# A change to a kernel

A Trainium2 kernel in Tile. Each change is traced through the code before it is run; then its result is given, and at the end why.

## The inputs

From the reference program:

~~~python
D_MODEL = 1024
BATCH = 1
SEQ = 512
DEPTH = 1
GRID_W = 64
CTX_LEN = 256
D_MIX = D_MODEL
D_POOL = D_MIX // 2
POOL_WINDOWS = (2, 4, 8, 16)
POOL_GW = D_POOL // len(POOL_WINDOWS)
D_ATTN = D_MIX - D_POOL
NA_HEADS = 8
NA_HEAD_DIM = D_ATTN // NA_HEADS
NA_KH_MAX = 8
NA_KW = 16
D_IN = D_POOL + 3 * D_ATTN
PEER_HEADS = 8
PEER_NKEYS = 128
PEER_N_EXPERTS = PEER_NKEYS * PEER_NKEYS
PEER_TOPK = 16
PEER_DKEY = 256
PEER_TOKEN_BLOCK = 128
N_MOD = 6
EPS = 1e-6
kernel_name = 'hybrid_pool_natten_peer_dit_layer'
_drawn_inputs = setup_inputs
def setup_inputs(seed: int = 0) -> dict:
    key = jax.random.key(seed)
    ks = jax.random.split(key, 18)
    f32 = jnp.float32
    D = D_MODEL
    def nrm(k, shape, s):
        return jax.random.normal(k, shape, f32) * s
    return {
        'x': nrm(ks[0], (BATCH, SEQ, D), 1.0),
        'c': nrm(ks[1], (BATCH, D), 1.0),
        'ctx': nrm(ks[2], (BATCH, CTX_LEN, D), 1.0),
        'c_ctx': nrm(ks[3], (D,), 1.0),
        'ada_w': nrm(ks[4], (DEPTH, D, N_MOD * D), 0.5 * D ** -0.5),
        'ada_b': nrm(ks[5], (DEPTH, N_MOD * D), 0.01),
        'norm1_g': 1.0 + nrm(ks[6], (DEPTH, D), 0.05),
        'w_in': nrm(ks[7], (DEPTH, D, D_IN), D ** -0.5),
        'pool_w': nrm(ks[8], (DEPTH, len(POOL_WINDOWS), POOL_GW, POOL_GW), POOL_GW ** -0.5),
        'pool_scale': 1.0 + nrm(ks[9], (DEPTH, D_POOL), 0.1),
        'na_rpb': nrm(ks[10], (DEPTH, NA_HEADS, 2 * NA_KH_MAX - 1, 2 * NA_KW - 1), 0.2),
        'w_out': nrm(ks[11], (DEPTH, D_MIX, D), D_MIX ** -0.5),
        'norm2_g': 1.0 + nrm(ks[12], (DEPTH, D), 0.05),
        'peer_wq': nrm(ks[13], (DEPTH, D, PEER_HEADS * PEER_DKEY), D ** -0.5),
        'peer_keys': nrm(ks[14], (DEPTH, PEER_HEADS, 2, PEER_NKEYS, PEER_DKEY // 2), (PEER_DKEY // 2) ** -0.5),
        'peer_u': nrm(ks[15], (DEPTH, PEER_N_EXPERTS, D), D ** -0.5),
        'peer_v': nrm(ks[16], (DEPTH, PEER_N_EXPERTS, D), 0.5),
        'final_g': 1.0 + nrm(ks[17], (D,), 0.05),
    }
def setup_inputs(seed=0):
    import zlib
    import numpy as np
    out = dict(_drawn_inputs(seed))
    spreads = {}
    factors = {'ctx': 2.667, 'ada_b': 4.277, 'norm1_g': 4.156, 'na_rpb': 8.0, 'norm2_g': 2.827}
    for name, (base, spread) in spreads.items():
        noise = np.random.default_rng([zlib.crc32(name.encode()), seed]).standard_normal(out[name].shape)
        drawn = base * np.exp(spread * noise) if base else spread * noise
        out[name] = jnp.asarray(drawn.astype(out[name].dtype))
    for name, factor in factors.items():
        out[name] = (out[name] * factor).astype(out[name].dtype)
    return out
~~~

## The kernel

This version passes the check below.

~~~python
from contextlib import ExitStack
import concourse.bass as bass
import concourse.tile as tile
from concourse import mybir
F32 = mybir.dt.float32
F32R = mybir.dt.float32r
BF = mybir.dt.bfloat16
F16 = mybir.dt.float16
I32 = mybir.dt.int32
U32 = mybir.dt.uint32
AF = mybir.ActivationFunctionType
OP = mybir.AluOpType
AX = mybir.AxisListType
P = 128
D = 1024
KC = D // P
SEQ = 512
CTX = 256
H = 8
NK = 128
TOPK = 16
EPS = 1e-6
NEG = -1e30
TD = 384
NAHEAD = 48
AH0 = 28
TW = 32
NTB = TD // TW
TB = 16
GSCALE = 32768.0
WCH = 4
SIZES = [16 // (a + 1) for a in range(16)]
STARTS = [sum(SIZES[:a]) for a in range(16)]
NCAND = sum(SIZES)
WINDOWS = (2, 4, 8, 16)
def build(tc, A, out, taps=None):
    nc = tc.nc
    es = ExitStack()
    with es:
        _build(tc, nc, es, A, out, taps or {})
def _build(tc, nc, es, A, out, taps):
    PS = bass.MemoryType.PSUM
    persist = es.enter_context(tc.tile_pool(name="persist", bufs=1))
    stream = es.enter_context(tc.tile_pool(name="stream", bufs=1))
    dram = es.enter_context(tc.tile_pool(name="dram", bufs=1, space=bass.MemoryType.DRAM))
    ps1 = es.enter_context(tc.tile_pool(name="ps1", bufs=2, space=PS))
    def tap(name, ap):
        if name in taps:
            nc.sync.dma_start(taps[name], ap)
    act = nc.scalar.activation
    def mm3(o, lh, ll, rh, rl, start, stop):
        nc.tensor.matmul(o, lh, rh, start=start, stop=False)
        nc.tensor.matmul(o, lh, rl, start=False, stop=False)
        nc.tensor.matmul(o, ll, rh, start=False, stop=stop)
    def split(x, hi, lo):
        act(hi, x, AF.Copy)
        nc.vector.tensor_sub(lo, x, hi.bitcast(F32))
    dma_engines = [nc.sync]
    def load_raw(src, eng=None):
        t = stream.tile([P, KC, 256], F32, tag="raw", name="raw", bufs=3)
        (eng or nc.sync).dma_start(t, src)
        return t
    def load_split(src):
        t = load_raw(src)
        hi = stream.tile([P, KC, 256], F32R, tag="whi", name="whi", bufs=2)
        lo = stream.tile([P, KC, 256], F32R, tag="wlo", name="wlo", bufs=2)
        split(t, hi, lo)
        return hi, lo
    identf = persist.tile([P, P], F32, name="identf")
    nc.sync.dma_start(identf, A["ident"])
    small = persist.tile([P, 68], F32, name="small")
    nc.sync.dma_start(small, A["small"])
    g1T, g2T, psc, adab = small[:, 0:8], small[:, 8:16], small[:, 16:20], small[:, 20:68]
    edge = persist.tile([P, 64], F32, name="edge")
    nc.sync.dma_start(edge, A["edge"])
    mhalf = persist.tile([P, 8], F32, name="mhalf")
    nc.vector.memset(mhalf, -0.5)
    xq = [persist.tile([P, D], F32, name=f"xq{t}") for t in range(4)]
    modT = persist.tile([P, 48, 2], F32, name="modT")
    front = ExitStack()
    fp = front.enter_context(tc.tile_pool(name="front", bufs=1))
    psf = front.enter_context(tc.tile_pool(name="psf", bufs=2, space=PS))
    ccr = fp.tile([P, 16], F32, name="ccr")
    nc.sync.dma_start(ccr, A["cc"])
    cc = persist.tile([P, KC, 2], F32, name="cc")
    ccf = cc.rearrange("p k c -> p (k c)")
    et = fp.tile([P, 16], F32, name="et")
    act(et, ccr, AF.Exp, scale=-1.0)
    nc.vector.tensor_scalar_add(et, et, 1.0)
    nc.vector.reciprocal(et, et)
    nc.vector.tensor_mul(ccf, ccr, et)
    ones = persist.tile([P, P], F32, name="ones")
    nc.vector.memset(ones, 1.0)
    def load_ada(c, kp):
        t = stream.tile([P, 2, D], F32, tag="raw", name="awr", bufs=3)
        nc.sync.dma_start(t, A["ada"][c, kp])
        return t
    def ada_pe(c):
        pts = [ps1.tile([P, 512], F32, tag="p1", name="pada") for _ in range(2)]
        for kp in range(4):
            w = load_ada(c, kp)
            for j in range(2):
                k = 2 * kp + j
                for n in range(2):
                    nc.tensor.matmul(pts[n][0:2, :], cc[:, k, :], w[:, j, n * 512:(n + 1) * 512],
                                     start=k == 0, stop=k == KC - 1)
        rows = [fp.tile([2, 512], F32, tag="pr", name="arow", bufs=3) for _ in range(2)]
        for n in range(2):
            act(rows[n], pts[n][0:2, :], AF.Copy)
        pt = psf.tile([P, 512], F32, tag="O", name="pada2")
        for k in range(KC):
            nc.tensor.transpose(pt[:, 2 * k:2 * k + 2], rows[k // 4][:, (k % 4) * P:(k % 4 + 1) * P], identf[0:2, 0:2])
        nc.vector.tensor_add(modT[:, 8 * c:8 * c + 8, :], pt[:, 0:16].rearrange("p (a c) -> p a c", c=2),
                             adab[:, 8 * c:8 * c + 8][:, :, None].to_broadcast([P, 8, 2]))
    def ada_dve(c, pool, tag, bufs):
        acc = pool.tile([P, D], F32, tag=tag, name="aacc", bufs=bufs)
        for kp in range(4):
            w = load_ada(c, kp)
            for j in range(2):
                k = 2 * kp + j
                if k == 0:
                    nc.vector.tensor_scalar(acc, w[:, j, :], cc[:, k, 0:1], None, op0=OP.mult)
                else:
                    nc.vector.scalar_tensor_tensor(acc, w[:, j, :], cc[:, k, 0:1], acc, op0=OP.mult, op1=OP.add)
        return acc
    def ada_col(c, acc):
        pt = ps1.tile([P, 512], F32, tag="p1", name="pcol")
        for k in range(KC):
            nc.tensor.matmul(pt[:, k:k + 1], acc[:, k * P:(k + 1) * P], ones[:, 0:1], start=True, stop=True)
        nc.vector.tensor_add(modT[:, 8 * c:8 * c + 8, 0], pt[:, 0:8], adab[:, 8 * c:8 * c + 8])
    def ada_row(c, acc, row, pool):
        for n in range(2):
            b = pool.tile([1, 512], F32, tag="pr" if pool is fp else "cand", name="brow", bufs=3 if pool is fp else 1)
            hs = slice(n * 512, (n + 1) * 512)
            nc.scalar.dma_start(b, A["ada_b"][c:c + 1, hs])
            nc.vector.tensor_add(acc[0:1, hs], acc[0:1, hs], b)
            pt = ps1.tile([P, 512], F32, tag="p1", name="prow")
            nc.tensor.matmul(pt, ones, acc[:, n * 512:(n + 1) * 512], start=True, stop=True)
            act(row[:, n * 512:(n + 1) * 512], pt, AF.Copy)
    ada_pe(0)
    ada_pe(1)
    for t in range(4):
        nc.scalar.dma_start(xq[t], A["x"][t * P:(t + 1) * P, :])
    cxt = []
    for t in range(2):
        c_ = fp.tile([P, D], F32, tag="cx", name="cx", bufs=2)
        nc.scalar.dma_start(c_, A["ctx"][t * P:(t + 1) * P, :])
        cxt.append(c_)
    am1 = fp.tile([P, KC, 2], F32, name="am1")
    nc.vector.tensor_scalar_add(am1, modT[:, 8:16, :], 1.0)
    nc.vector.tensor_mul(am1, am1, g1T[:, :, None].to_broadcast([P, KC, 2]))
    def rstd_of(x, pool):
        st = pool.tile([P, 2], F32, tag="st", name="st", bufs=4)
        scr = pool.tile([P, D], BF, tag="pool", name="sq", bufs=3)
        act(scr, x, AF.Square, accum_out=st[:, 0:1])
        nc.vector.tensor_scalar(st[:, 1:2], st[:, 0:1], 1.0 / D, EPS, op0=OP.mult, op1=OP.add)
        nc.gpsimd.tensor_tensor(st[:, 0:1], st[:, 1:2], mhalf[:, 0:1], op=OP.pow)
        return st[:, 0:1]
    def norm_T(tiles, a_of, b_of, hi, lo, runs, pool, pst, keep=None):
        n = len(tiles)
        dg = pool.tile([P, 4, P], F32, tag="pr", name="dg", bufs=3)
        for t, x in enumerate(tiles):
            r = rstd_of(x, pool)
            nc.vector.tensor_scalar(dg[:, t, :], identf, r, None, op0=OP.mult)
        for k in range(KC):
            pt = pst.tile([P, 512], F32, tag="T", name="pT")
            for t in range(n):
                nc.tensor.matmul(pt[:, t * P:(t + 1) * P], tiles[t][:, k * P:(k + 1) * P], dg[:, t, :],
                                 start=True, stop=True)
            tmp = pool.tile([P, 512], F32, tag="pr", name="htmp", bufs=3)
            for dst, src in runs:
                act(dst(tmp), src(pt), AF.Identity, bias=b_of(k), scale=a_of(k))
            w = n * P
            nc.vector.tensor_copy(hi[:, k, :w], tmp[:, :w])
            nc.vector.tensor_sub(lo[:, k, :w], tmp[:, :w], hi[:, k, :w].bitcast(F32))
            if keep is not None:
                keep(k, tmp)
    chi = fp.tile([P, KC, CTX], F32R, tag="m8", name="chi", bufs=2)
    clo = fp.tile([P, KC, CTX], F32R, tag="m8", name="clo", bufs=2)
    norm_T(cxt, lambda k: am1[:, k, 1:2], lambda k: modT[:, k, 1:2], chi, clo,
           [(lambda t: t[:, :CTX], lambda p: p[:, :CTX])], fp, psf)
    hhi = persist.tile([P, KC, SEQ], F32R, tag="hhi", name="hhi")
    hlo = persist.tile([P, KC, SEQ], F32R, tag="hlo", name="hlo")
    def edges(t):
        return t.rearrange("p (a c) -> p a c", c=64)[:, ::7, :]
    norm_T(xq, lambda k: am1[:, k, 0:1], lambda k: modT[:, k, 0:1], hhi, hlo,
           [(lambda t: t[:, 64:448], lambda p: p[:, 0:384]),
            (edges, lambda p: p[:, 384:512].rearrange("p (a c) -> p a c", c=64))], fp, psf)
    VN = [fp.tile([P, 512], F32, name=f"vn{t}") for t in range(6)]
    KT = [fp.tile([P, SEQ + CTX], F32, name=f"kT{j}") for j in range(4)]
    QZ = [fp.tile([P, 2, SEQ], F32, name=f"qz{j}") for j in range(4)]
    for j in range(4):
        nc.vector.memset(QZ[j][64:128, 0, :], 0.0)
        nc.vector.memset(QZ[j][0:64, 1, :], 0.0)
    xps = []
    for g in (4, 5, 6, 7, 2, 3, 0, 1):
        whi, wlo = load_split(A["w_in"][g])
        sec, half = divmod(g, 2)
        if sec == 3:
            for t in range(6):
                pt = psf.tile([P, 512], F32, tag="S", name="pz")
                sh, sl = (hhi, hlo) if t < 4 else (chi, clo)
                c0 = (t if t < 4 else t - 4) * P
                for k in range(KC):
                    mm3(pt[:, :256], sh[:, k, c0:c0 + P], sl[:, k, c0:c0 + P], whi[:, k, :], wlo[:, k, :],
                        k == 0, k == KC - 1)
                act(VN[t][:, half * 256:half * 256 + 256], pt[:, :256], AF.Copy)
            continue
        for j in range(2):
            jj = half * 2 + j
            cs = slice(j * P, (j + 1) * P)
            pt = psf.tile([P, 512], F32, tag="S", name="pz")
            for k in range(KC):
                mm3(pt, whi[:, k, cs], wlo[:, k, cs], hhi[:, k, :], hlo[:, k, :], k == 0, k == KC - 1)
            if sec == 2:
                act(KT[jj][:, :SEQ], pt, AF.Copy)
                pc = psf.tile([P, 512], F32, tag="O", name="pz2")
                for k in range(KC):
                    mm3(pc[:, :CTX], whi[:, k, cs], wlo[:, k, cs], chi[:, k, :], clo[:, k, :], k == 0, k == KC - 1)
                act(KT[jj][:, SEQ:], pc[:, :CTX], AF.Copy)
            elif sec == 1:
                for e in range(2):
                    r = slice(e * 64, e * 64 + 64)
                    act(QZ[jj][r, e, 0:384], pt[r, 64:448], AF.Copy, scale=0.125)
                    act(QZ[jj][r, e, 384:512].rearrange("p (a c) -> p a c", c=64), edges(pt[r, :]), AF.Copy, scale=0.125)
            else:
                xp = fp.tile([P, 528], F32, tag="xp", name="xp", bufs=4)
                nc.vector.memset(xp[:, 0:8], 0.0)
                nc.vector.memset(xp[:, 520:528], 0.0)
                act(xp[:, 8:520].rearrange("p (r c) -> p r c", c=64), pt.rearrange("p (c r) -> p r c", r=8), AF.Copy)
                xps.append(xp)
    mixh = persist.tile([P, KC, SEQ], F32R, tag="hhi", name="mixh")
    mixl = persist.tile([P, KC, SEQ], F32R, tag="hlo", name="mixl")
    def pooling(g, x):
        w = WINDOWS[g]
        pw = fp.tile([P, P], F32, tag="pw", name="pw", bufs=2)
        nc.scalar.dma_start(pw, A["pool_w"][g])
        s = fp.tile([P, 528], F32, tag="pool", name="pl", bufs=3)
        nc.vector.tensor_add(s[:, 1:528], x[:, 0:527], x[:, 1:528])
        lo_, hi_ = 1, 528
        step = 1
        while step * 2 < w:
            s2 = fp.tile([P, 528], F32, tag="pool", name="pl", bufs=3)
            a, b = lo_ + step, hi_ - step
            nc.vector.tensor_add(s2[:, a:b], s[:, a - step:b - step], s[:, a + step:b + step])
            s, lo_, hi_, step = s2, a, b, step * 2
        hw = w // 2
        nc.vector.tensor_mul(s[:, 8:8 + hw], s[:, 8:8 + hw], edge[:, g * 16:g * 16 + hw])
        nc.vector.tensor_mul(s[:, 520 - hw:520], s[:, 520 - hw:520], edge[:, g * 16 + 8:g * 16 + 8 + hw])
        po = fp.tile([P, 512], F32, tag="pool", name="po", bufs=3)
        sv = s[:, 8:520].rearrange("p (r c) -> p c r", c=64)
        xv = x[:, 8:520].rearrange("p (r c) -> p c r", c=64)
        pv = po.rearrange("p (c r) -> p c r", r=8)
        for d0, s0, n in ((0, 8, 48), (48, 0, 8), (56, 56, 8)):
            nc.vector.scalar_tensor_tensor(pv[:, d0:d0 + n, :], sv[:, s0:s0 + n, :], 1.0 / w, xv[:, s0:s0 + n, :],
                                           op0=OP.mult, op1=OP.subtract)
        pt = ps1.tile([P, 512], F32, tag="p1", name="pp")
        nc.tensor.matmul(pt, pw, po, start=True, stop=True)
        ps_ = fp.tile([P, 512], F32, tag="pool", name="psd", bufs=3)
        act(ps_, pt, AF.Copy, scale=psc[:, g:g + 1])
        nc.vector.tensor_copy(mixh[:, g, :], ps_)
        nc.vector.tensor_sub(mixl[:, g, :], ps_, mixh[:, g, :].bitcast(F32))
    for g in range(4):
        pooling(g, xps[g])
    g1row = persist.tile([P, D], F32, tag="row", name="g1row")
    ada_row(2, ada_dve(2, fp, "m8", 2), g1row, fp)
    ada_col(3, ada_dve(3, fp, "m8", 2))
    ada_col(4, ada_dve(4, fp, "m8", 2))
    a2 = persist.tile([P, KC], F32, name="a2")
    nc.vector.tensor_scalar_add(a2, modT[:, 32:40, 0], 1.0)
    nc.vector.tensor_mul(a2, a2, g2T)
    btile = []
    for i in range(2):
        b = fp.tile([P, 3, 256], F32, name=f"bt{i}")
        nc.vector.memset(b[:, 1, :], 0.0)
        btile.append(b)
    bts = {}
    def scores(h, b):
        kt, qs = KT[h // 2], QZ[h // 2][:, h % 2, b * P:(b + 1) * P]
        if b == 0:
            bts[h] = btile[h % 2]
            nc.scalar.dma_start(bts[h][:, ::2, :], A["bias"][h].rearrange("b p n -> p b n"))
        bt = bts[h]
        sp = psf.tile([P, 512], F32, tag="S", name="ps")
        if b < 3:
            nc.tensor.matmul(sp[:, 0:256], qs, kt[:, b * P:b * P + 256], start=True, stop=True)
            nc.tensor.matmul(sp[:, 256:512], qs, kt[:, SEQ:SEQ + CTX], start=True, stop=True)
            kb = [b, b + 1, 4, 5]
        else:
            nc.tensor.matmul(sp[:, 0:256], qs, kt[:, SEQ:SEQ + CTX], start=True, stop=True)
            nc.tensor.matmul(sp[:, 256:384], qs, kt[:, 0:P], start=True, stop=True)
            nc.tensor.matmul(sp[:, 384:512], qs, kt[:, 384:512], start=True, stop=True)
            kb = [4, 5, 0, 3]
        pr = fp.tile([P, 512], F32, tag="pr", name="pr", bufs=3)
        st = fp.tile([P, 4], F32, tag="ast", name="ast", bufs=6)
        bias_ap = bt[:, b // 3:b // 3 + 2, :].rearrange("p a n -> p (a n)")
        nc.vector.tensor_tensor_reduce(pr, sp, bias_ap, op0=OP.add, op1=OP.max, scale=1.0,
                                       scalar=-3.0e38, accum_out=st[:, 0:1])
        nc.vector.tensor_scalar(st[:, 1:2], st[:, 0:1], -1.0, None, op0=OP.mult)
        act(pr, pr, AF.Exp, bias=st[:, 1:2], accum_out=st[:, 2:3])
        nc.vector.reciprocal(st[:, 3:4], st[:, 2:3])
        nc.vector.tensor_scalar(pr, pr, st[:, 3:4], None, op0=OP.mult)
        return h, b, pr, kb
    def turn(h, b, pr, kb):
        tp = psf.tile([P, 512], F32, tag="T", name="tp")
        for j in range(4):
            nc.tensor.transpose(tp[:, j * P:(j + 1) * P], pr[:, j * P:(j + 1) * P], identf)
        pT = fp.tile([P, 528], F32, tag="pool", name="pT", bufs=3)[:, :512]
        nc.vector.tensor_copy(pT, tp) if b % 2 else act(pT, tp, AF.Copy)
        return h, b, pT, kb
    ops = {}
    def values(h, b, pT, kb):
        if h % 2 == 0 and b == 0:
            ops[h // 2] = psf.tile([P, 512], F32, tag="O", name="op")
        op = ops[h // 2]
        e = (h % 2) * 64
        for j in range(4):
            nc.tensor.matmul(op[e:e + 64, b * P:(b + 1) * P], VN[kb[j]][:, h * 64:(h + 1) * 64],
                             pT[:, j * P:(j + 1) * P], start=j == 0, stop=j == 3)
        if h % 2 == 1 and b == 3:
            k = 4 + h // 2
            act(mixh[:, k, :], op, AF.Copy)
            nc.vector.tensor_sub(mixl[:, k, :], op, mixh[:, k, :].bitcast(F32))
    q1, q2 = [], []
    for n in range(4 * H + 3):
        if n < 4 * H:
            q1.append(scores(n // 4, n % 4))
        if n >= 1 and q1 and (len(q1) > 2 or n >= 4 * H):
            q2.append(turn(*q1.pop(0)))
        if len(q2) > 1 or (n >= 4 * H and q2):
            values(*q2.pop(0))
    while q1:
        q2.append(turn(*q1.pop(0)))
    while q2:
        values(*q2.pop(0))
    for g in range(4):
        whi, wlo = load_split(A["w_out"][g])
        cs = slice(g * 256, (g + 1) * 256)
        for t in range(4):
            ts_ = slice(t * P, (t + 1) * P)
            pt = psf.tile([P, 512], F32, tag="S", name="po")
            for k in range(KC):
                mm3(pt[:, :256], mixh[:, k, ts_], mixl[:, k, ts_],
                    whi[:, k, :], wlo[:, k, :], k == 0, k == KC - 1)
            tmp = fp.tile([P, 512], F32, tag="pr", name="otmp", bufs=3)
            nc.vector.tensor_mul(tmp[:, :256], pt[:, :256], g1row[:, cs])
            nc.vector.tensor_add(xq[t][:, cs], xq[t][:, cs], tmp[:, :256])
    for t in range(4):
        tap(f"x1_{t}", xq[t])
    hhi = persist.tile([P, KC, SEQ], F32R, tag="hhi", name="h2hi")
    hlo = persist.tile([P, KC, SEQ], F32R, tag="hlo", name="h2lo")
    h2D = persist.tile([P, D], F32, tag="row", name="h2D")
    def keepD(k, tmp):
        pt = psf.tile([P, 512], F32, tag="O", name="pD")
        nc.tensor.transpose(pt[:, 0:P], tmp[:, 384:512], identf)
        act(h2D[:, k * P:(k + 1) * P], pt[:, 0:P], AF.Copy)
    norm_T(xq, lambda k: a2[:, k:k + 1], lambda k: modT[:, 24 + k, 0:1], hhi, hlo,
           [(lambda t: t, lambda p: p)], fp, psf, keepD)
    tap("h2D", h2D)
    front.close()
    late = es.enter_context(tc.tile_pool(name="late", bufs=1))
    ctx_manual = es.enter_context(tc.manual_schedule())
    w_dram = dram.tile([NTB, P, NK, TW], F32, name="w_dram")
    a_dram = dram.tile([NAHEAD // 2, P, 2, TD], F32, name="a_dram")
    srcs = [A["wq"][n] for n in range(8)] + [A["u4"][n] for n in range(NK // 2)]
    raws, parts = {}, {}
    def ld(n):
        if n < len(srcs):
            raws[n] = load_raw(srcs[n])
    def sp_w(n):
        if n < len(srcs):
            hi = stream.tile([P, KC, 256], F32R, tag="whi", name="whi", bufs=2)
            lo = stream.tile([P, KC, 256], F32R, tag="wlo", name="wlo", bufs=2)
            split(raws.pop(n), hi, lo)
            parts[n] = (hi, lo)
    def prod(n, half, cols):
        whi, wlo = parts[n]
        cs = slice(half * P, half * P + P)
        pt = ps1.tile([P, 512], F32, tag="p1", name="pa")
        for k in range(KC):
            mm3(pt[:, :cols], whi[:, k, cs], wlo[:, k, cs], hhi[:, k, :cols], hlo[:, k, :cols], k == 0, k == KC - 1)
        return pt
    route = ExitStack()
    kp = route.enter_context(tc.tile_pool(name="route", bufs=1))
    psk = route.enter_context(tc.tile_pool(name="psk", bufs=2, space=PS))
    rank = kp.tile([P, 32], F32, name="rank")
    nc.sync.dma_start(rank, A["rank"])
    rankb = kp.tile([P, 2, 16], F16, name="rankb")
    nc.vector.tensor_copy(rankb, rank.rearrange("p (a r) -> p a r", r=16))
    SV = [kp.tile([P, 16, 16], F32, name=f"sv{t}") for t in range(4)]
    SI = [kp.tile([P, 16, 16], U32, name=f"si{t}") for t in range(4)]
    TBS = (3, 0, 1, 2)
    score = ExitStack()
    qp = score.enter_context(tc.tile_pool(name="score", bufs=1))
    keyt, qts = {}, {}
    def wq_unit(hp):
        if hp % 2 == 0:
            keyt[hp // 2] = qp.tile([P, 2, NK], F32, tag="keys", name="keys", bufs=4)
            nc.sync.dma_start(keyt[hp // 2], A["keys"][:, hp:hp + 2, :])
        pt = prod(hp // 2, hp % 2, SEQ)
        qts[hp] = qp.tile([P, SEQ], F32, tag="qT", name="pqT", bufs=8)
        act(qts[hp], pt, AF.Copy)
    def topk_unit(q, t):
        sp = psk.tile([P, 512], F32, tag="S", name="psc")
        for j in range(4):
            hp = 4 * q + j
            nc.tensor.matmul(sp[:, j * P:(j + 1) * P], qts[hp][:, t * P:(t + 1) * P], keyt[hp // 2][:, hp % 2, :],
                             start=True, stop=True)
        sc = qp.tile([P, 4, NK], F32, tag="sc", name="sc", bufs=2)
        act(sc, sp.rearrange("p (a n) -> p a n", n=NK), AF.Copy)
        for j in range(4):
            hp = 4 * q + j
            nc.vector.max(SV[t][:, hp, 0:8], sc[:, j, :])
            nc.vector.max_index(SI[t][:, hp, 0:8], SV[t][:, hp, 0:8], sc[:, j, :])
            nc.vector.match_replace(sc[:, j, :], SV[t][:, hp, 0:8], sc[:, j, :], -3.4e38)
            nc.vector.max(SV[t][:, hp, 8:16], sc[:, j, :])
            nc.vector.max_index(SI[t][:, hp, 8:16], SV[t][:, hp, 8:16], sc[:, j, :])
    state = dict(ahead=0, pair=None)
    def ahead_unit():
        i = state["ahead"]
        if i >= NAHEAD:
            return
        state["ahead"] += 1
        n, e = divmod(i, 2)
        if e == 0:
            ld(8 + n + 3)
            sp_w(8 + n + 1)
            state["pair"] = late.tile([P, 2, TD], F32, tag="a2", name="apair", bufs=2)
        pt = prod(8 + n, e, TD)
        act(state["pair"][:, e, :], pt[:, :TD], AF.Gelu)
        if e == 1:
            nc.scalar.dma_start(a_dram[n], state["pair"])
    for n in range(3):
        ld(n)
    sp_w(0)
    for u in range(20):
        if u < 16:
            if u % 2 == 0:
                sp_w(u // 2 + 1)
                ld(u // 2 + 3)
            wq_unit(u)
        else:
            ahead_unit()
        if u >= 4:
            topk_unit((u - 4) // 4, TBS[(u - 4) % 4])
    score.close()
    wp_ = route.enter_context(tc.tile_pool(name="wbuild", bufs=1))
    iota = wp_.tile([P, NK, TB], F16, name="iota")
    nc.gpsimd.iota(iota, pattern=[[1, NK], [0, TB]], base=0, channel_multiplier=0,
                   allow_small_or_imprecise_dtypes=True)
    ED = persist.tile([P, P], I32, name="eD")
    GD = persist.tile([P, P], F32, name="gD")
    slots = {}
    def decode(t):
        sv4 = SV[t].rearrange("p (h s) k -> p h s k", s=2)
        cand = wp_.tile([P, H, NCAND], F32, tag="cand", name="cand", bufs=1)
        for a in range(8):
            n = SIZES[a]
            nc.vector.tensor_add(cand[:, :, STARTS[a]:STARTS[a] + n],
                                 sv4[:, :, 0, a:a + 1].to_broadcast([P, H, n]), sv4[:, :, 1, 0:n])
        nc.vector.tensor_add(cand[:, :, STARTS[8]:], sv4[:, :, 0, 8:16],
                             sv4[:, :, 1, 0:1].to_broadcast([P, H, 8]))
        tv = wp_.tile([P, H, 16], F32, tag="tv", name="tv", bufs=2)
        pos = wp_.tile([P, H, 16], U32, tag="pos", name="pos", bufs=2)
        for h in range(H):
            nc.vector.max(tv[:, h, 0:8], cand[:, h, :])
            nc.vector.max_index(pos[:, h, 0:8], tv[:, h, 0:8], cand[:, h, :])
            nc.vector.match_replace(cand[:, h, :], tv[:, h, 0:8], cand[:, h, :], -3.4e38)
            nc.vector.max(tv[:, h, 8:16], cand[:, h, :])
            nc.vector.max_index(pos[:, h, 8:16], tv[:, h, 8:16], cand[:, h, :])
            if h == 3:
                yield
        ge = wp_.tile([P, H, 16], F32, tag="ge", name="ge", bufs=2)
        gs = wp_.tile([P, H], F32, tag="gs", name="gs", bufs=2)
        nc.vector.tensor_sub(ge, tv, tv[:, :, 0:1].to_broadcast([P, H, 16]))
        act(ge, ge, AF.Exp)
        yield
        sib = wp_.tile([P, H, 2, 16], F16, tag="sib", name="sib", bufs=1)
        nc.vector.tensor_copy(sib.rearrange("p h s k -> p (h s) k"), SI[t])
        dsi = wp_.tile([P, H, 2, 16], F16, tag="dsi", name="dsi", bufs=1)
        nc.vector.tensor_copy(dsi[:, :, :, 0:1], sib[:, :, :, 0:1])
        nc.vector.tensor_sub(dsi[:, :, :, 1:16], sib[:, :, :, 1:16], sib[:, :, :, 0:15])
        posb = wp_.tile([P, H, 16], F16, tag="posb", name="posb", bufs=2)
        nc.vector.tensor_copy(posb, pos)
        B4 = [P, H, 16, 16]
        geb = wp_.tile(B4, F16, tag="ohi", name="geb", bufs=1)
        prd = wp_.tile(B4, F16, tag="G", name="prd", bufs=4)
        def tree(dst):
            n = 8
            while n > 1:
                nc.vector.tensor_add(prd[:, :, :, 0:n], prd[:, :, :, 0:n], prd[:, :, :, n:2 * n])
                n //= 2
            nc.vector.tensor_add(dst, prd[:, :, :, 0], prd[:, :, :, 1])
        nc.vector.tensor_tensor(geb, posb[:, :, :, None].to_broadcast(B4),
                                rankb[:, 0, None, None, :].to_broadcast(B4), op=OP.is_ge)
        nc.vector.tensor_mul(prd, geb, dsi[:, :, 0, None, :].to_broadcast(B4))
        iN = wp_.tile([P, H, 16], F32, tag="iN", name="iN", bufs=2)
        tree(iN)
        nc.vector.tensor_reduce(gs, ge, AX.X, OP.add)
        nc.vector.reciprocal(gs, gs)
        gate = GD.rearrange("p (h k) -> p h k", k=16) if t == 3 else ge
        nc.vector.tensor_mul(gate, ge, gs[:, :, None].to_broadcast([P, H, 16]))
        yield
        nc.vector.tensor_mul(prd, geb, rankb[:, 1, None, None, :].to_broadcast(B4))
        bN = wp_.tile([P, H, 16], F16, tag="bN", name="bN", bufs=2)
        tree(bN)
        nc.vector.tensor_sub(bN, posb, bN)
        yield
        nc.vector.tensor_tensor(geb, bN[:, :, :, None].to_broadcast(B4),
                                iota[:, None, None, 0:16, 0].to_broadcast(B4), op=OP.is_ge)
        nc.vector.tensor_mul(prd, geb, dsi[:, :, 1, None, :].to_broadcast(B4))
        jN = wp_.tile([P, H, 16], F32, tag="jN", name="jN", bufs=2)
        tree(jN)
        if t == 3:
            nc.vector.scalar_tensor_tensor(ED.rearrange("p (h k) -> p h k", k=16), iN, float(NK), jN,
                                           op0=OP.mult, op1=OP.add)
            tap("eD", ED)
            tap("gD", GD)
            yield
            return
        yield
        flat = lambda z: z.rearrange("p h k -> p (h k)")
        tp = psk.tile([P, 512], F32, tag="S", name="ptr")
        for j, z in enumerate((iN, jN, gate)):
            nc.tensor.transpose(tp[:, j * P:(j + 1) * P], flat(z), identf)
        sl = kp.tile([P, 4, P], F16, name=f"sl{t}")
        act(sl[:, 0:2, :], tp[:, 0:256].rearrange("p (a n) -> p a n", n=P), AF.Copy)
        gT = wp_.tile([P, P], F32, tag="gT", name="gT", bufs=2)
        act(gT, tp[:, 256:384], AF.Copy, scale=GSCALE)
        nc.vector.tensor_copy(sl[:, 2, :], gT)
        nc.vector.tensor_sub(sl[:, 3, :], gT, sl[:, 2, :])
        slots[t] = sl
    BSH = [P, NK, TB]
    stgs = {}
    def wbatch_dve(t, tb):
        sl = slots[t]
        def bc(m):
            return sl[:, m, None, tb * TB:(tb + 1) * TB].to_broadcast(BSH)
        ohi = wp_.tile(BSH, F16, tag="ohi", name="ohi", bufs=1)
        ohj = wp_.tile(BSH, F16, tag="ohj", name="ohj", bufs=2)
        nc.vector.tensor_tensor(ohi, iota, bc(0), op=OP.is_equal)
        nc.vector.tensor_tensor(ohj, iota, bc(1), op=OP.is_equal)
        G = []
        for m in range(2):
            gm = wp_.tile(BSH, F16, tag="G", name="gm", bufs=4)
            nc.vector.tensor_mul(gm, ohi, bc(2 + m))
            G.append(gm)
        return t, tb, ohj, G
    def wbatch_pe(t, tb, ohj, G):
        w, b = divmod(tb * TB, TW)
        if b == 0:
            stgs[0] = wp_.tile([P, NK, TW], F32, tag="stg", name="stg", bufs=2)
        stg = stgs[0]
        for q in range(TB // 4):
            wp = psk.tile([P, 4, P], F32, tag="W", name="wp", bufs=4)
            for x in range(4):
                for m in range(2):
                    nc.tensor.matmul(wp[:, x, :], ohj[:, :, q * 4 + x], G[m][:, :, q * 4 + x],
                                     start=m == 0, stop=m == 1)
            o0 = b + q * 4
            act(stg[:, :, o0:o0 + 4], wp.rearrange("p t i -> p i t"), AF.Copy, scale=1.0 / GSCALE)
        if b + TB == TW:
            nc.scalar.dma_start(w_dram[t * (P // TW) + w], stg)
    def wphase():
        pend = None
        for t in (0, 1, 2):
            for tb in range(P // TB):
                nxt = wbatch_dve(t, tb)
                if pend is not None:
                    wbatch_pe(*pend)
                pend = nxt
                yield
        wbatch_pe(*pend)
        yield
    for t in TBS:
        for _ in decode(t):
            ahead_unit()
    g2row = late.tile([P, D], F32, name="g2row")
    nstep = 3 * P // TB + 1
    for x, _ in enumerate(wphase()):
        while state["ahead"] < NAHEAD and (NAHEAD - state["ahead"]) > (NAHEAD - AH0) * (nstep - 1 - x) // nstep:
            ahead_unit()
    ada_row(5, ada_dve(5, wp_, "stg", 2), g2row, wp_)
    route.close()
    mp = es.enter_context(tc.tile_pool(name="mainp", bufs=1))
    psa = es.enter_context(tc.tile_pool(name="psa", bufs=1, space=PS))
    acc = [[psa.tile([P, 512], F32, name=f"acc{t}_{c}") for c in range(2)] for t in range(TD // P)]
    accD = mp.tile([P, D], F32, name="accD")
    nc.vector.memset(accD, 0.0)
    dots = persist.tile([P, P], F32, name="dots")
    wD = persist.tile([P, P], F32, name="wD")
    grows = {}
    gops = [("u", s) for s in range(P)] + [("v", s) for s in range(P)]
    def g_issue(m):
        if m < len(gops):
            kind, s = gops[m]
            r = mp.tile([P, D], F32, tag="gr", name="gr", bufs=4)
            nc.gpsimd.indirect_dma_start(out=r, out_offset=None, in_=A[kind],
                                         in_offset=bass.IndirectOffsetOnAxis(ap=ED[:, s:s + 1], axis=0))
            grows[m] = r
    def g_use(m):
        kind, s = gops[m]
        r = grows.pop(m)
        if kind == "u":
            j = mp.tile([P, D], BF, tag="junk", name="junk", bufs=1)
            nc.vector.scalar_tensor_tensor(j, r, 1.0, h2D, op0=OP.mult, op1=OP.mult, accum_out=dots[:, s:s + 1])
            if s % 16 == 15:
                c = slice(s - 15, s + 1)
                act(wD[:, c], dots[:, c], AF.Gelu)
                nc.vector.tensor_mul(wD[:, c], wD[:, c], GD[:, c])
        else:
            nc.vector.scalar_tensor_tensor(accD, r, wD[:, s:s + 1], accD, op0=OP.mult, op1=OP.add)
    na, nf = NAHEAD // WCH, (NK - NAHEAD) // WCH
    order = []
    ia = 0
    for f in range(nf):
        order.append(na + f)
        while ia < na and (ia + 1) * nf <= (f + 1) * na:
            order.append(ia)
            ia += 1
    order += list(range(ia, na))
    seq = [g * WCH + c for g in order for c in range(WCH)]
    fresh = [i // 2 for i in seq if i >= NAHEAD and i % 2 == 0]
    nxt_raw = {n: fresh[x + 2] if x + 2 < len(fresh) else None for x, n in enumerate(fresh)}
    wts, vrs, aps, avals, was, vs = {}, {}, {}, {}, {}, {}
    def m_w(x):
        if x < NK and x % WCH == 0:
            i = seq[x]
            wt = mp.tile([P, NTB, WCH, TW], F32, tag="wt", name="wt", bufs=2)
            nc.sync.dma_start(wt, w_dram[:, :, i:i + WCH, :].rearrange("b j i t -> j b i t"))
            for c in range(WCH):
                wts[i + c] = wt[:, :, c, :]
    def m_va(x):
        if x < NK and x % 2 == 0:
            i = seq[x]
            vr = mp.tile([P, 2, D], F32, tag="vraw", name="vraw", bufs=2)
            nc.sync.dma_start(vr, A["v"][i * P:(i + 2) * P, :].rearrange("(a p) d -> p a d", p=P))
            ap_ = None
            if i < NAHEAD:
                ap_ = late.tile([P, 2, TD], F32, tag="a2", name="apair2", bufs=2)
                nc.sync.dma_start(ap_, a_dram[i // 2])
            for e in range(2):
                vrs[i + e] = vr[:, e, :]
                if ap_ is not None:
                    avals[i + e] = ap_[:, e, :]
    def m_u(x):
        if x < NK and seq[x] >= NAHEAD and seq[x] % 2 == 0:
            n = seq[x] // 2
            if 8 + n not in raws:
                ld(8 + n)
            if nxt_raw[n] is not None and 8 + nxt_raw[n] not in raws:
                ld(8 + nxt_raw[n])
            if 8 + n not in parts:
                sp_w(8 + n)
    def m_a(x):
        if x < NK and seq[x] >= NAHEAD:
            i = seq[x]
            pt = prod(8 + i // 2, i % 2, TD)
            avals[i] = mp.tile([P, TD], F32, tag="a1", name="a1", bufs=3)
            act(avals[i], pt[:, :TD], AF.Gelu)
    def m_b(x):
        if x < NK:
            i = seq[x]
            wa = mp.tile([P, TD], F32, tag="wa", name="wa", bufs=2)
            wah = mp.tile([P, TD], F32R, tag="wah", name="wah", bufs=2)
            wal = mp.tile([P, TD], F32R, tag="wal", name="wal", bufs=2)
            nc.vector.tensor_mul(wa.rearrange("p (b t) -> p b t", t=TW),
                                 avals.pop(i).rearrange("p (b t) -> p b t", t=TW), wts.pop(i))
            vh = mp.tile([P, D], F32R, tag="vh", name="vh", bufs=2)
            vl = mp.tile([P, D], F32R, tag="vl", name="vl", bufs=2)
            act(wah, wa, AF.Copy)
            act(vh, vrs[i], AF.Copy)
            nc.vector.tensor_sub(vl, vrs.pop(i), vh.bitcast(F32))
            nc.vector.tensor_sub(wal, wa, wah.bitcast(F32))
            was[i] = (wah, wal)
            vs[i] = (vh, vl)
    def m_c(x):
        i = seq[x]
        wah, wal = was.pop(i)
        vh, vl = vs.pop(i)
        for t in range(TD // P):
            ts_ = slice(t * P, (t + 1) * P)
            for c in range(2):
                cs = slice(c * 512, (c + 1) * 512)
                mm3(acc[t][c], wah[:, ts_], wal[:, ts_], vh[:, cs], vl[:, cs], x == 0, x == NK - 1)
    gm = 0
    for m in range(3):
        g_issue(m)
    m_w(0)
    m_va(0)
    m_u(0)
    m_va(2)
    m_a(0)
    m_u(1)
    m_u(2)
    m_a(1)
    m_b(0)
    for x in range(NK):
        m_w(x + 4)
        m_va(x + 4)
        m_u(x + 3)
        m_a(x + 2)
        m_b(x + 1)
        while gm < len(gops) and gm * NK < (x + 1) * len(gops):
            g_issue(gm + 3)
            g_use(gm)
            gm += 1
        m_c(x)
    fgrow = mp.tile([P, 2, D], F32, tag="vraw", name="fgrow", bufs=2)[:, 0, :]
    nc.sync.dma_start(fgrow, bass.AP(tensor=A["fg"].tensor, offset=A["fg"].offset, ap=[[0, P], [1, D]]))
    for t in (3, 0, 1, 2):
        y = mp.tile([P, D], F32, tag="gr", name="y", bufs=4)
        if t == 3:
            nc.vector.tensor_mul(y, accD, g2row)
        else:
            for c in range(2):
                cs = slice(c * 512, (c + 1) * 512)
                nc.vector.tensor_mul(y[:, cs], acc[t][c], g2row[:, cs])
        nc.vector.tensor_add(y, y, xq[t])
        o = mp.tile([P, D], F32, tag="gr", name="o", bufs=4)
        r = rstd_of(y, mp)
        nc.vector.scalar_tensor_tensor(o, y, r, fgrow, op0=OP.mult, op1=OP.mult)
        nc.sync.dma_start(out[t * P:(t + 1) * P, :], o)
def _orders():
    import numpy as np
    tp = np.concatenate([np.arange(64, 448), np.arange(0, 64), np.arange(448, 512)])
    col, row = tp // 8, tp % 8
    return row * 64 + col
def _layout(inp):
    import numpy as np
    n = {k: np.asarray(v) for k, v in inp.items()}
    perm = _orders()
    f = np.float32
    def cols(w, g):
        return w.reshape(KC, P, -1, g).transpose(2, 1, 0, 3)
    def colv(v):
        return v.reshape(-1, P).T
    ql = np.arange(P)[:, None]
    kl = np.arange(256)[None, :]
    rpb = n["na_rpb"][0]
    dr = kl % 8 - ql % 8 + 7
    bias = np.full((H, 2, P, 256), NEG, f)
    dc = kl // 8 - ql // 8
    ok = (dc >= 0) & (dc < 16)
    qi, ki = np.nonzero(ok)
    bias[:, 0, qi, ki] = rpb[:, dr[qi, ki], (dc - 8 + 15)[qi, ki]]
    qc = np.where(ql < 64, ql // 8, 56 + (ql - 64) // 8)
    kc = np.where(kl < 128, kl // 8, 48 + (kl - 128) // 8)
    ok = (ql < 64) == (kl < 128)
    qi, ki = np.nonzero(ok)
    bias[:, 1, qi, ki] = rpb[:, dr[qi, ki], (kc - qc + 15)[qi, ki]]
    edge = np.ones((4, 16), f)
    for g, w in enumerate(WINDOWS):
        for t in range(w // 2):
            edge[g, t] = w / (t + w // 2)
            p = SEQ - w // 2 + t
            edge[g, 8 + t] = w / (SEQ - (p - w // 2))
    rank = np.zeros((2, 16), f)
    rank[0] = STARTS
    rank[1, 1:] = SIZES[:-1]
    small = np.zeros((P, 68), f)
    small[:, 0:8] = colv(n["norm1_g"][0])
    small[:, 8:16] = colv(n["norm2_g"][0])
    small[:, 16:20] = colv(n["pool_scale"][0])
    small[:, 20:68] = colv(n["ada_b"][0])
    cc = np.stack([colv(n["c"][0]), colv(n["c_ctx"])], axis=2).reshape(P, 16)
    a = {
        "x": n["x"][0][perm],
        "ctx": n["ctx"][0],
        "cc": cc,
        "small": small,
        "edge": np.broadcast_to(edge.reshape(1, 64), (P, 64)),
        "rank": np.broadcast_to(rank.reshape(1, 32), (P, 32)),
        "ident": np.eye(P, dtype=f),
        "ada": n["ada_w"][0].reshape(4, 2, P, 6, D).transpose(3, 0, 2, 1, 4),
        "ada_b": n["ada_b"][0].reshape(6, D),
        "w_in": cols(n["w_in"][0], 256),
        "w_out": cols(n["w_out"][0], 256),
        "wq": cols(n["peer_wq"][0], 256),
        "pool_w": n["pool_w"][0],
        "bias": bias,
        "keys": n["peer_keys"][0].reshape(16, NK, P).transpose(2, 0, 1),
        "u4": n["peer_u"][0].reshape(NK // 2, 256, KC, P).transpose(0, 3, 2, 1),
        "u": n["peer_u"][0],
        "v": n["peer_v"][0],
        "fg": n["final_g"].reshape(1, D),
    }
    return {k: np.ascontiguousarray(v) for k, v in a.items()}, perm
def make(arrays, taps=()):
    import concourse.bacc as _bacc
    nc = _bacc.Bacc("TRN2", target_bir_lowering=False, num_devices=1)
    A = {k: nc.dram_tensor("in_" + k, v.shape, mybir.dt.from_np(v.dtype), kind="ExternalInput").ap()
         for k, v in arrays.items()}
    out = nc.dram_tensor("out_0", (SEQ, D), F32, kind="ExternalOutput").ap()
    T = {k: nc.dram_tensor(k, s, dt, kind="ExternalOutput").ap() for k, s, dt in taps}
    with tile.TileContext(nc) as tc:
        build(tc, A, out, T)
    return nc
def kernel(**inputs):
    import numpy as np
    from concourse.bass_utils import run_bass_kernel_spmd as _run
    arrays, perm = _layout(inputs)
    nc = make(arrays)
    r = _run(nc, [{"in_" + k: v for k, v in arrays.items()}], core_ids=[0])
    got = r.results[0]["out_0"]
    res = np.empty((1, SEQ, D), np.float32)
    res[0, perm] = got
    return res
~~~

## The check

Each version is built for the chip and then run in the instruction-level simulator with its race detector on. The run must end, and the outputs must be finite and agree with the reference within bounds. A version can fail by a data race, a semaphore race, a deadlock, NaN or inf, wrong values, a read of memory that it has not written, or a refusal by the build. The simulator fills memory that was never written with NaN and refuses most reads of bytes that still belong to an earlier tile. Tile gives a tile its slot at its first write; tiles of one tag take their slots in the order in which the code first writes them, while other ready work may be reordered; a deadlock over slots is found when the kernel is built.

## Change 1, to the kernel above

~~~diff
--- before.py
+++ after.py
@@ -400,6 +400,15 @@
         pt = prod(hp // 2, hp % 2, SEQ)
         qts[hp] = qp.tile([P, SEQ], F32, tag="qT", name="pqT", bufs=8)
         act(qts[hp], pt, AF.Copy)
+    def top16(rows):
+        for o in (0, 8):
+            for v, x, r in rows:
+                nc.vector.max(v[:, o:o + 8], r)
+            for v, x, r in rows:
+                nc.vector.max_index(x[:, o:o + 8], v[:, o:o + 8], r)
+            if o == 0:
+                for v, x, r in rows:
+                    nc.vector.match_replace(r, v[:, 0:8], r, -3.4e38)
     def topk_unit(q, t):
         sp = psk.tile([P, 512], F32, tag="S", name="psc")
         for j in range(4):
@@ -408,13 +417,7 @@
                              start=True, stop=True)
         sc = qp.tile([P, 4, NK], F32, tag="sc", name="sc", bufs=2)
         act(sc, sp.rearrange("p (a n) -> p a n", n=NK), AF.Copy)
-        for j in range(4):
-            hp = 4 * q + j
-            nc.vector.max(SV[t][:, hp, 0:8], sc[:, j, :])
-            nc.vector.max_index(SI[t][:, hp, 0:8], SV[t][:, hp, 0:8], sc[:, j, :])
-            nc.vector.match_replace(sc[:, j, :], SV[t][:, hp, 0:8], sc[:, j, :], -3.4e38)
-            nc.vector.max(SV[t][:, hp, 8:16], sc[:, j, :])
-            nc.vector.max_index(SI[t][:, hp, 8:16], SV[t][:, hp, 8:16], sc[:, j, :])
+        top16([(SV[t][:, 4 * q + j, :], SI[t][:, 4 * q + j, :], sc[:, j, :]) for j in range(4)])
     state = dict(ahead=0, pair=None)
     def ahead_unit():
         i = state["ahead"]
@@ -462,14 +465,8 @@
                              sv4[:, :, 1, 0:1].to_broadcast([P, H, 8]))
         tv = wp_.tile([P, H, 16], F32, tag="tv", name="tv", bufs=2)
         pos = wp_.tile([P, H, 16], U32, tag="pos", name="pos", bufs=2)
-        for h in range(H):
-            nc.vector.max(tv[:, h, 0:8], cand[:, h, :])
-            nc.vector.max_index(pos[:, h, 0:8], tv[:, h, 0:8], cand[:, h, :])
-            nc.vector.match_replace(cand[:, h, :], tv[:, h, 0:8], cand[:, h, :], -3.4e38)
-            nc.vector.max(tv[:, h, 8:16], cand[:, h, :])
-            nc.vector.max_index(pos[:, h, 8:16], tv[:, h, 8:16], cand[:, h, :])
-            if h == 3:
-                yield
+        top16([(tv[:, h, :], pos[:, h, :], cand[:, h, :]) for h in range(H)])
+        yield
         ge = wp_.tile([P, H, 16], F32, tag="ge", name="ge", bufs=2)
         gs = wp_.tile([P, H], F32, tag="gs", name="gs", bufs=2)
         nc.vector.tensor_sub(ge, tv, tv[:, :, 0:1].to_broadcast([P, H, 16]))
@@ -580,7 +577,6 @@
     for x, _ in enumerate(wphase()):
         while state["ahead"] < NAHEAD and (NAHEAD - state["ahead"]) > (NAHEAD - AH0) * (nstep - 1 - x) // nstep:
             ahead_unit()
-    ada_row(5, ada_dve(5, wp_, "stg", 2), g2row, wp_)
     route.close()
     mp = es.enter_context(tc.tile_pool(name="mainp", bufs=1))
     psa = es.enter_context(tc.tile_pool(name="psa", bufs=1, space=PS))
@@ -674,15 +670,40 @@
             nc.vector.tensor_sub(wal, wa, wah.bitcast(F32))
             was[i] = (wah, wal)
             vs[i] = (vh, vl)
-    def m_c(x):
-        i = seq[x]
-        wah, wal = was.pop(i)
-        vh, vl = vs.pop(i)
-        for t in range(TD // P):
+    def m_c(x, tbs):
+        wah, wal = was[seq[x]]
+        vh, vl = vs[seq[x]]
+        for t in tbs:
             ts_ = slice(t * P, (t + 1) * P)
             for c in range(2):
                 cs = slice(c * 512, (c + 1) * 512)
                 mm3(acc[t][c], wah[:, ts_], wal[:, ts_], vh[:, cs], vl[:, cs], x == 0, x == NK - 1)
+    alate = {}
+    def ada_use(x):
+        if x in alate:
+            k, w = alate.pop(x)
+            if k == 0:
+                nc.vector.tensor_scalar(g2row, w, cc[:, k, 0:1], None, op0=OP.mult)
+            else:
+                nc.vector.scalar_tensor_tensor(g2row, w, cc[:, k, 0:1], g2row, op0=OP.mult, op1=OP.add)
+    def ada_late(x):
+        k, r = divmod(x - 16, 2)
+        if r == 0 and 0 <= k < KC:
+            w = mp.tile([P, D], F32, tag="gr", name="awl", bufs=4)
+            nc.sync.dma_start(w, A["ada"][5, k // 2, :, k % 2, :])
+            alate[x + 1] = (k, w)
+        if x == 34:
+            for n in range(2):
+                hs = slice(n * 512, (n + 1) * 512)
+                b = mp.tile([1, 512], F32, tag="junk", name="brow", bufs=1)
+                nc.sync.dma_start(b, A["ada_b"][5:6, hs])
+                nc.vector.tensor_add(g2row[0:1, hs], g2row[0:1, hs], b)
+                pt = ps1.tile([P, 512], F32, tag="p1", name="prow")
+                nc.tensor.matmul(pt, ones, g2row[:, hs], start=True, stop=True)
+                act(g2row[:, hs], pt, AF.Copy)
+    gcost = [2 if i >= NAHEAD else 1 for i in seq]
+    gtot = sum(gcost[:-3])
+    gdone = 0
     gm = 0
     for m in range(3):
         g_issue(m)
@@ -701,11 +722,18 @@
         m_u(x + 3)
         m_a(x + 2)
         m_b(x + 1)
-        while gm < len(gops) and gm * NK < (x + 1) * len(gops):
+        ada_use(x)
+        gdone += gcost[x]
+        while gm < len(gops) and gm * gtot < gdone * len(gops):
             g_issue(gm + 3)
             g_use(gm)
             gm += 1
-        m_c(x)
+        ada_late(x)
+        if x < NK - 2:
+            m_c(x, (0, 1, 2))
+    for t in range(TD // P):
+        for x in (NK - 2, NK - 1):
+            m_c(x, (t,))
     fgrow = mp.tile([P, 2, D], F32, tag="vraw", name="fgrow", bufs=2)[:, 0, :]
     nc.sync.dma_start(fgrow, bass.AP(tensor=A["fg"].tensor, offset=A["fg"].offset, ap=[[0, P], [1, D]]))
     for t in (3, 0, 1, 2):
~~~

### Trace

1. The diff, hunk by hunk.
   - `top16(rows)` is new. It issues `max`, `max_index` and `match_replace` over all rows in turn, instead of row by row.
   - `topk_unit` calls it with four rows of `sc`, `SV[t]` and `SI[t]`. `decode` calls it with eight rows of `cand`, `tv` and `pos`. The yield at `h == 3` becomes one yield after the call.
   - `ada_row(5, ada_dve(5, wp_, "stg", 2), g2row, wp_)` goes. That removes four "raw" loads, an "stg" tile, two "cand" tiles and two "p1" tiles.
   - `m_c(x, tbs)` takes a list of row blocks and no longer pops its dicts.
   - `ada_use` and `ada_late` are new. They touch "gr" (4 slots), "junk" (1 slot), "p1" (2 banks), `g2row`, `cc` and `ones`.
   - `gcost`, `gtot` and `gdone` pace the gathers.
   - `m_c` for x = 126 and 127 moves behind the loop, with t outermost.

2. Does `top16` keep each row's chain? For o = 0 and row j it runs `max` into `v[:, 0:8]`, then `max_index` on the unmodified `r`, then `match_replace(r, v[:, 0:8], r, -3.4e38)`. For o = 8 it runs `max` and `max_index` on the replaced row. That is the old five-instruction order per row, and rows share no bytes (`sc[:, j, :]`, `SV[t][:, 4*q+j, :]`). Shapes are as before: [P,8] outputs, 128-wide `sc` rows and NCAND-wide `cand` rows.

3. `max_index` and `match_replace` are each a value load followed by a search. Could the grouping split such a pair? The Trainium skill's Vector page describes MATCH_VALUE_LOAD + FIND_INDEX_8 and MATCH_VALUE_LOAD + MATCH_REPLACE_8 as pairs of instructions. Each builder call here passes its own value operand, so each search has its own load and nothing depends on a load left by another row. All tile dependencies between calls are read-after-write on named tiles, and Tile puts in their waits. Closed.

4. Yield count in `decode`: after `top16`, after Exp, after the gate, after `bN`, and the last one (in the `t == 3` branch or before `flat`). That is five, as before. So `ahead_unit` runs 4 + 20 = 24 times before `wphase`. At the last x = 24 the condition is `48 - ahead > 20*0//25 = 0`, so all 48 are done and every `a_dram` pair is stored.

5. What went with the removed block? `g2row` was written there and is read only in the tail (`nc.vector.tensor_mul(y, accD, g2row)`). Its new first write is `tensor_scalar(g2row, w, cc[:, 0, 0:1], ...)`. The "raw" slots still hold 33 and 34 from the ahead phase. `m_u(0)` finds 32 in `parts` but not in `raws`, so it loads it again into the third slot. That tile's only accessor is its DMA, so it is released after that. The missing "awr" tiles only free slots.

6. `ada_late`, first trip at x = 16: k = 0, r = 0. The source `A["ada"][5, 0, :, 0, :]` comes from an array of shape (6,4,P,2,D), giving [P, D] for a [P, D] tile. The entry is `alate[17] = (0, w)`. At x = 17, `ada_use` overwrites `g2row` with w * cc. Middle trip x = 22: k = 3, source `[5,1,:,1,:]`, which is rows 384..511 of `ada_w` and matches `cc[:, 3, 0:1]`. Last trip x = 30: k = 7, used at x = 31. At x = 32 and 34, k is 8 and 9 and is barred by `k < KC`. All eight terms are in before x = 34.

7. Slots of "gr": does w squeeze out a gather? After the `while`, tiles gm, gm+1 and gm+2 are live: three of four slots. w takes the one that `g_use(gm-1)` released. At x+1, `ada_use(x)` stands before `g_issue(gm + 3)`, so w's only reader is earlier in code and its slot is free again.

8. That holds only if a slot is taken from those free. Strict rotation would hand `g_issue(gm+3)` the slot of tile gm, which is used only afterwards. The slot rule is a free pool. The passing code also shows it inside the manual schedule: with raws 33 and 34 held out of 3 slots, the old `ada_dve(5)` put four "raw" tiles one after another through the third. Rotation would have demanded 33's slot on the second of them. `norm_T` does likewise, with `dg` held in "pr" over eight `htmp`. The lock suspicion closes.

9. Queue order around w: the sync DMA of w waits for a Vector `g_use` of iteration x or earlier. Vector's `ada_use` at x+1 waits for that DMA. The gpsimd gather then waits for `ada_use`. Each wait points to an instruction earlier in the code, so there is no cycle, though sync prefetch may be held up a little.

10. x = 34, n = 0: `b` is [1,512] F32 = 2048 bytes in "junk", and [P,1024] BF is also 2048 bytes, so there is no growth. Its DMA waits for the last `j`'s Vector write. `tensor_add(g2row[0:1, hs], g2row[0:1, hs], b)` has both inputs starting at partition 0, so the quadrants match. For n = 1, b waits for that add, and the next `j` waits for the second add.

11. The matmul `ones` x `g2row[:, hs]` is fp32 to fp32, 512 columns, one bank of "p1". Six `acc` banks plus two "p1" banks make eight. `start=True` clears bits in its own bank only, so the open `acc` groups are untouched. `act(g2row[:, hs], pt, AF.Copy)` overwrites the half that the matmul has read, and it waits for the matmul through `pt`. The "p1" tiles of `m_a(36)` and earlier have their Gelu reads earlier in code. The column sum plus the bias on row 0 equals the old `ada_row`.

12. Gather pacing: 80 entries cost 2 and 48 cost 1, so 208. `order` ends with group 31 and then group 11, so the last three entries cost 1 and `gtot` = 205. At x = 0: gdone = 2 and gm*205 < 512 gives gm = 0, 1, 2. At x = 124: gdone = 205, and the loop runs until gm = 256. All 256 gathers are used, u still before v, and `wD` columns are complete before the first v. `g_issue` guards m >= 256.

13. Deferred `m_c`: at x = 126, `m_b(127)` needs slots of the two-slot tags `wah`, `wal`, `vh` and `vl`. Holders are 125 and 126. `m_c(125, (0,1,2))` ran at x = 125 because 125 < 126, so 125's slots are released. 126 and 127 then fill both slots, and no later `m_b` allocates, since `m_b(128)` is guarded. Does leaving the dict entries hold a slot? Release follows accessors. `qts` likewise keeps sixteen tiles referenced over eight slots.

14. After the loop, for t = 0, x = 126 and then 127 go into `acc[0][c]`, with `stop` true at 127. `start` is true only at x = 0, inside the loop. Each bank gets all 128 terms in the old order. The tail reads `acc[t][c]` after them through tile dependencies.

15. Space: no new tag and no larger tile in any pool. The names `cc`, `ones`, `ps1` and `g2row` live in persist, ps1 and late, all still open in the main phase.

16. Weighing: no step leads to a failure. The riskiest new access is w in the full "gr" ring, which is closed by `ada_use(x)` standing before `g_issue(gm + 3)`, together with allocation from free slots. The forecast is a pass. Residual doubt rests on slot choice under the manual schedule.

Verdict before the run: it passes the check (chance of passing: 90 in 100).

### Result

The version passed the check.

## Why change 1 passed

A near version deadlocked:

~~~text
DeadlockException: Deadlock detected!
Tile gr_7843 (needed by I-7846, InstDMACopy from kernel.py::594) is waiting for a slot of tag 'gr' (without tag= or offset=, a tile's tag is its name) of pool 'mainp' (bufs=4); all of that tag's slots are held by gr_7693, gr_7760, gr_7766, gr_7837.
Tile awl_7833 (needed by I-7834, InstDMACopy from kernel.py::685) is waiting for a slot of tag 'vraw' of pool 'mainp' (bufs=2); all of that tag's slots are held by vraw_7640, vraw_7792.
If the tiles on a line above must be live at the same time, raise bufs= for their tag or give some of them another tag.
  line 827, in kernel: nc = make(arrays)
  line 820, in make: with tile.TileContext(nc) as tc:
~~~

From that version to this one:

~~~diff
--- before.py
+++ after.py
@@ -679,15 +679,18 @@
                 cs = slice(c * 512, (c + 1) * 512)
                 mm3(acc[t][c], wah[:, ts_], wal[:, ts_], vh[:, cs], vl[:, cs], x == 0, x == NK - 1)
+    alate = {}
+    def ada_use(x):
+        if x in alate:
+            k, w = alate.pop(x)
+            if k == 0:
+                nc.vector.tensor_scalar(g2row, w, cc[:, k, 0:1], None, op0=OP.mult)
+            else:
+                nc.vector.scalar_tensor_tensor(g2row, w, cc[:, k, 0:1], g2row, op0=OP.mult, op1=OP.add)
     def ada_late(x):
-        kp_, r = divmod(x - 16, 4)
-        if r == 0 and 0 <= kp_ < 4:
-            w = mp.tile([P, 2, D], F32, tag="vraw", name="awl", bufs=2)
-            nc.sync.dma_start(w, A["ada"][5, kp_])
-            for j in range(2):
-                k = 2 * kp_ + j
-                if k == 0:
-                    nc.vector.tensor_scalar(g2row, w[:, j, :], cc[:, k, 0:1], None, op0=OP.mult)
-                else:
-                    nc.vector.scalar_tensor_tensor(g2row, w[:, j, :], cc[:, k, 0:1], g2row, op0=OP.mult, op1=OP.add)
+        k, r = divmod(x - 16, 2)
+        if r == 0 and 0 <= k < KC:
+            w = mp.tile([P, D], F32, tag="gr", name="awl", bufs=4)
+            nc.sync.dma_start(w, A["ada"][5, k // 2, :, k % 2, :])
+            alate[x + 1] = (k, w)
         if x == 34:
             for n in range(2):
@@ -720,5 +723,5 @@
         m_a(x + 2)
         m_b(x + 1)
-        ada_late(x)
+        ada_use(x)
         gdone += gcost[x]
         while gm < len(gops) and gm * gtot < gdone * len(gops):
@@ -726,4 +729,5 @@
             g_use(gm)
             gm += 1
+        ada_late(x)
         if x < NK - 2:
             m_c(x, (0, 1, 2))
~~~

The late `ada` load is the place that could most easily have broken, because it borrows a slot of a tag whose other tiles are freed by later code.

In the near version `awl` took "vraw", 2 slots. At x = 16, `m_va(x + 4)` has written the pair for positions 20 and 21. The pair for 18 and 19 is still unread, because `m_b(17)` finishes only the pair 16, 17. Both slots are therefore held until `m_b(18)` and `m_b(19)`, which are coded after the load. The message shows this: `awl_7833` waits while `vraw_7640` and `vraw_7792` hold the tag. The stuck gather `gr_7843` is likely a consequence, since the Vector reads that free "gr" stand behind the blocked multiply.

In this version `w` uses "gr", 4 slots. `ada_late(x)` stands after the `while`, where `g_use(gm)` has left three gathers live, so one slot is free. `ada_use(x)` stands before the next `g_issue(gm + 3)`, so `w` has its only reader before a gather needs that slot.

The rule, from the message and this code: in the manually scheduled part, a tile must find a slot whose last reader does not stand behind work that waits for that tile.

On a chip. No chip run of this version is shown, and a pass in the simulator leaves that open.

The trace in hindsight. The forecast was right, and step 7 decided it, with step 9 excluding a cycle between queues. One statement is false. Step 3: "All tile dependencies between calls are read-after-write". `max_index` reads `r` and `match_replace` then overwrites `r`, which is write-after-read, and Tile tracks that kind too.

The other counts recompute: 24 ahead units before `wphase`, `gtot` 205, gm = 0, 1, 2 at x = 0, all 256 gathers by x = 124, and eight PSUM banks. Step 8 inferred the free-slot choice from the passing code's three "raw" slots. The pass settles the residual doubt about it for this schedule.

To carry over. When a load is added to a shared tag inside a manually scheduled pipeline, count the tiles still unread at that exact line. Then check that the new tile's last reader does not stand behind work that waits for the next allocation that needs its slot.
